# A change to a kernel

A Trainium2 kernel in Tile. Each change is traced through the code before it is run; then its result is given, and at the end why.

## The inputs

From the reference program:

~~~python
D_MODEL = 2048
BATCH = 1
SEQ = 256
DEPTH = 2
GRID_W = 64
POOL_WINDOWS = (2, 4, 8, 16)
POOL_GROUPS = 4
POOL_GROUP_W = D_MODEL // 16
POOL_W = POOL_GROUPS * POOL_GROUP_W
ATT_HEAD_DIM = 128
ATT_HEADS = (D_MODEL - POOL_W) // ATT_HEAD_DIM
ATT_KV_HEADS = 4
ATT_GROUP = ATT_HEADS // ATT_KV_HEADS
Q_W = ATT_HEADS * ATT_HEAD_DIM
KV_W = ATT_KV_HEADS * ATT_HEAD_DIM
Q_BLOCK = 128
ROPE_THETA = 10000.0
AB_IN_W = POOL_W + Q_W + 2 * KV_W
AB_OUT_W = POOL_W + Q_W
MLSTM_HEADS = 8
MLSTM_HEAD_DIM = D_MODEL // MLSTM_HEADS
MLSTM_W = MLSTM_HEADS * MLSTM_HEAD_DIM
MLSTM_CHUNK = 64
C_IN_W = 4 * MLSTM_W + 4 * MLSTM_HEADS
FORGET_BIAS = 3.0
D_FF = 5632
CONV_WIDTH = 3
NORM_EPS = 1e-6
kernel_name = "hybrid_pool_gqa_mlstm_convffn_encoder"
_drawn_inputs = setup_inputs
def setup_inputs(seed: int = 0) -> dict:
    key = jax.random.key(seed)
    ks = jax.random.split(key, 20)
    n_even = (DEPTH + 1) // 2
    n_odd = DEPTH // 2
    f32 = jnp.float32
    def dense(k, shape, fan_in):
        return jax.random.normal(k, shape, f32) * (fan_in ** -0.5)
    def gain(k, shape):
        return 1.0 + 0.02 * jax.random.normal(k, shape, f32)
    x = jax.random.normal(ks[0], (BATCH, SEQ, D_MODEL), f32)
    norm_mix = gain(ks[1], (DEPTH, D_MODEL))
    norm_ffn = gain(ks[2], (DEPTH, D_MODEL))
    w_in_ab = dense(ks[3], (n_even, D_MODEL, AB_IN_W), D_MODEL)
    pool_w = dense(ks[4], (n_even, POOL_GROUPS, POOL_GROUP_W, POOL_GROUP_W), POOL_GROUP_W)
    pool_scale = gain(ks[5], (n_even, POOL_W))
    q_norm = gain(ks[6], (n_even, ATT_HEAD_DIM))
    k_norm = gain(ks[7], (n_even, ATT_HEAD_DIM))
    w_out_ab = dense(ks[8], (n_even, AB_OUT_W, D_MODEL), AB_OUT_W)
    w_in_c = dense(ks[9], (n_odd, D_MODEL, C_IN_W), D_MODEL)
    gate_base = jnp.array([0.0, FORGET_BIAS, 0.0, FORGET_BIAS], f32)[None, :, None]
    b_gate_c = (gate_base + 0.1 * jax.random.normal(ks[10], (n_odd, 4, MLSTM_HEADS), f32)).reshape(
        n_odd, 4 * MLSTM_HEADS
    )
    h_norm_c = gain(ks[11], (n_odd, MLSTM_W))
    w_out_c = dense(ks[12], (n_odd, MLSTM_W, D_MODEL), MLSTM_W)
    w_up = dense(ks[13], (DEPTH, D_MODEL, 2 * D_FF), D_MODEL)
    conv_w = dense(ks[14], (DEPTH, CONV_WIDTH, 2 * D_FF), CONV_WIDTH)
    conv_b = 0.02 * jax.random.normal(ks[15], (DEPTH, 2 * D_FF), f32)
    w_down = dense(ks[16], (DEPTH, D_FF, D_MODEL), D_FF)
    return {
        "x": x,
        "norm_mix": norm_mix,
        "norm_ffn": norm_ffn,
        "w_in_ab": w_in_ab,
        "pool_w": pool_w,
        "pool_scale": pool_scale,
        "q_norm": q_norm,
        "k_norm": k_norm,
        "w_out_ab": w_out_ab,
        "w_in_c": w_in_c,
        "b_gate_c": b_gate_c,
        "h_norm_c": h_norm_c,
        "w_out_c": w_out_c,
        "w_up": w_up,
        "conv_w": conv_w,
        "conv_b": conv_b,
        "w_down": w_down,
    }
def setup_inputs(seed=0):
    import zlib
    import numpy as np
    out = dict(_drawn_inputs(seed))
    spreads = {}
    factors = {'pool_scale': 4.151,
     'q_norm': 8.0,
     'k_norm': 8.0,
     'h_norm_c': 23.05,
     'norm_ffn': 3.138,
     'conv_b': 3.208}
    for name, (base, spread) in spreads.items():
        noise = np.random.default_rng([zlib.crc32(name.encode()), seed]).standard_normal(out[name].shape)
        drawn = base * np.exp(spread * noise) if base else spread * noise
        out[name] = jnp.asarray(drawn.astype(out[name].dtype))
    for name, factor in factors.items():
        out[name] = (out[name] * factor).astype(out[name].dtype)
    return out
~~~

## The kernel

This version passes the check below.

~~~python
from contextlib import ExitStack
import numpy as np
import concourse.bass as bass
import concourse.tile as tile
from concourse import mybir
from concourse._compat import with_exitstack
F32 = mybir.dt.float32
F32R = mybir.dt.float32r
AF = mybir.ActivationFunctionType
ALU = mybir.AluOpType
AX = mybir.AxisListType
PSUM = bass.MemoryType.PSUM
P = 128
D = 2048
S = 256
KT = D // P
GRID_W = 64
THETA = 10000.0
EPS = 1e-6
HD = 128
HEADS = 12
KVH = 4
GROUP = HEADS // KVH
WINDOWS = (2, 4, 8, 16)
MH = 8
MD = 256
DFF = 5632
FT = DFF // P
FCH = [8, 8, 8, 8, 8, 4]
CH = 8
NEG = -1.0e30
ATT_PARTS = [[4 + h for h in range(8)], [0, 1, 2, 3], [4 + h for h in range(8, 12)]]
ML_PARTS = [list(range(12)), list(range(12, 16))]
C_GAIN = 0
C_ID = 64
C_ONE = C_ID + P
C_CONV = C_ONE + P
C_PSC = C_CONV + 2 * 88 * 4
C_HN = C_PSC + 4
NC_ALL = C_HN + 16
A_QN = 0
A_COS = A_QN + 512
A_PW = A_COS + 512
A_INV = A_PW + 512
NC_ATT = A_INV + 1024
M_MSK = 0
M_BG = M_MSK + 512
NC_ML = M_BG + 32
class Stream:
    def __init__(self, nc, wpool, spool, srcs, load_ahead, split_ahead):
        self.nc, self.wpool, self.spool, self.srcs = nc, wpool, spool, srcs
        self.la, self.sa = load_ahead, split_ahead
        self.w, self.hl = {}, {}
        self.n_load = self.n_split = self.at = 0
    def _load(self):
        i = self.n_load
        w = self.wpool.tile([P, CH * P], F32, tag="w", name=f"w{i}")
        self.nc.sync.dma_start(w, self.srcs[i])
        self.w[i] = w
        self.n_load += 1
    def _split(self):
        i = self.n_split
        w = self.w.pop(i)
        hl = self.spool.tile([P, 2, CH * P], F32R, tag="hl", name=f"hl{i}")
        self.nc.scalar.copy(hl[:, 0, :], w)
        self.nc.vector.tensor_sub(hl[:, 1, :], w, hl[:, 0, :].bitcast(F32))
        self.hl[i] = hl
        self.n_split += 1
    def ahead(self, i):
        n = len(self.srcs)
        while self.n_load < min(n, i + self.la + 1):
            if self.n_load >= self.n_split + self.la - self.sa + 1:
                self._split()
            self._load()
        while self.n_split < min(n, i + self.sa + 1):
            self._split()
    def next(self):
        i = self.at
        self.ahead(i)
        self.at += 1
        return self.hl.pop(i)
class Weave:
    def __init__(self):
        self.t, self.q = 0.0, []
    def add(self, gen, delay=0.0):
        e = [self.t + delay, gen]
        self.q.append(e)
        return e
    def _run(self, e):
        try:
            e[0] = self.t + next(e[1])
        except StopIteration:
            self.q.remove(e)
    def tick(self, dt):
        self.t += dt
        for e in self.q:
            if e[0] <= self.t:
                self._run(e)
                break
    def until(self, done):
        while self.q and not done():
            e = min(self.q, key=lambda e: e[0])
            self.t = max(self.t, e[0])
            self._run(e)
@with_exitstack
def trunk(ctx: ExitStack, tc: tile.TileContext, xT, call, catt, cml, wgate, weights, out):
    nc = tc.nc
    v, a, g, pe = nc.vector, nc.scalar, nc.gpsimd, nc.tensor
    def pool(name, bufs, **kw):
        return ctx.enter_context(tc.tile_pool(name=name, bufs=bufs, **kw))
    cp = pool("const", 1)
    xp = pool("xres", 1)
    actp = pool("act", 1)
    wp = pool("wraw", 6)
    sp = pool("wsplit", 4)
    smp = pool("small", 2)
    sm1 = pool("small1", 1)
    mmp = pool("mm", 2, space=PSUM)
    psp = pool("ps", 4, space=PSUM)
    cst = cp.tile([P, NC_ALL], F32, tag="call", name="cst")
    a.dma_start(cst[:, :C_CONV], call[:, :C_CONV])
    x = xp.tile([P, KT, S], F32, tag="x", name="x")
    st = Stream(nc, wp, sp, weights, 5, 2)
    for i in range(4):
        nc.sync.dma_start(x[:, 4 * i : 4 * i + 4, :], xT[:, 4 * i : 4 * i + 4, :])
        st.n_load < 3 and st._load()
    a.dma_start(cst[:, C_CONV:], call[:, C_CONV:])
    wv = Weave()
    ident = cst[:, C_ID : C_ID + P]
    ones = cst[:, C_ONE : C_ONE + P]
    def gain(n, k):
        c = C_GAIN + n * KT + k
        return cst[:, c : c + 1]
    def mm(out_, lhsT, rhs, start, stop):
        pe.matmul(out_, lhsT, rhs, start=start, stop=stop, skip_group_check=True)
    def rsqrt(ss, n, scale, name):
        t = smp.tile([P, n], F32, tag=f"rv{n}", name=f"rv_{name}")
        v.tensor_scalar(t, ss, scale, EPS, ALU.mult, ALU.add)
        y = smp.tile([P, n], F32, tag=f"ry{n}", name=f"ry_{name}")
        g.tensor_tensor(y, t, mhalf[:, :n], ALU.pow)
        e = smp.tile([P, n], F32, tag=f"re{n}", name=f"re_{name}")
        v.tensor_mul(e, y, y)
        v.tensor_mul(e, e, t)
        v.tensor_scalar(e, e, -0.5, 1.5, ALU.mult, ALU.add)
        v.tensor_mul(e, e, y)
        return e
    mhalf = cp.tile([P, 8], F32, tag="mhalf", name="mhalf")
    v.memset(mhalf, -0.5)
    class Norm:
        def __init__(self, n):
            self.n = n
            self.xx = actp.tile([P, KT, 2, S], F32R, tag="A", name=f"xx{n}")
            self.acc = sm1.tile([P, S], F32, tag="acc", name=f"acc{n}")
            self.done = 0
        def add(self, k, cnt):
            n = self.n
            for j in range(k, k + cnt):
                a.activation(self.xx[:, j, 0, :], x[:, j, :], AF.Copy, scale=gain(n, j))
                v.scalar_tensor_tensor(
                    self.xx[:, j, 1, :], x[:, j, :], gain(n, j),
                    self.xx[:, j, 0, :].bitcast(F32), ALU.mult, ALU.subtract)
                if self.done == 0:
                    a.activation(self.acc, x[:, j, :], AF.Square)
                else:
                    sq = smp.tile([P, S], F32, tag="sq", name=f"sq{n}_{j}")
                    a.activation(sq, x[:, j, :], AF.Square)
                    g.tensor_add(self.acc, self.acc, sq)
                self.done += 1
        def finish(self):
            n = self.n
            pt = psp.tile([P, 512], F32, tag="ps", name=f"nps{n}")
            for t in range(2):
                mm(pt[:, t : t + 1], self.acc[:, t * P : t * P + P], ones[:, 0:1], True, True)
            self.rcol = rsqrt(pt[:, 0:2], 2, 1.0 / D, f"n{n}")
            yield 2.5
            dg = smp.tile([P, 2, P], F32, tag="sq", name=f"dg{n}")
            for t in range(2):
                v.tensor_scalar_mul(dg[:, t, :], ident, self.rcol[:, t : t + 1])
            yield 1.0
            pr = psp.tile([P, 512], F32, tag="ps", name=f"npr{n}")
            mm(pr[:, 0:S], ones, dg.rearrange("p a b -> p (a b)"), True, True)
            self.R = sm1.tile([P, S], F32, tag="R", name=f"R{n}")
            v.tensor_copy(self.R, pr[:, 0:S])
        def finish_now(self):
            for _ in self.finish():
                pass
    def stat_group(act, kts, name):
        ps = mmp.tile([P, 2, 2, S], F32, tag="mm", name=name)
        stat_part(ps, act, kts, True, True)
        return ps
    def stat_part(ps, act, kts, first, last):
        n = len(kts)
        hl = None
        for i, k in enumerate(kts):
            if i % 4 == 0:
                hl = st.next()
            src = act(k)
            for m in range(2):
                c = ((i % 4) * 2 + m) * P
                mm(ps[:, m].rearrange("p a b -> p (a b)"), hl[:, 0, c : c + P],
                   src.rearrange("p a b -> p (a b)"), first and i == 0, False)
                mm(ps[:, m, 1, :], hl[:, 1, c : c + P], src[:, 0, :], False, last and i == n - 1)
            wv.tick(0.645)
    def mov_group(act, name):
        ps = mmp.tile([P, 2, 512], F32, tag="mm", name=name)
        hl = None
        for k in range(KT):
            if k % 2 == 0:
                hl = st.next()
            src = act(k)
            c = (k % 2) * 512
            for t in range(2):
                xh, xl = src[:, 0, t * P : t * P + P], src[:, 1, t * P : t * P + P]
                mm(ps[:, t, :], xh, hl[:, 0, c : c + 512], k == 0, False)
                mm(ps[:, t, :], xh, hl[:, 1, c : c + 512], False, False)
                mm(ps[:, t, :], xl, hl[:, 0, c : c + 512], False, k == KT - 1)
            wv.tick(1.29)
        return ps
    def gather(tp, ps, name):
        tb = tp.tile([P, 2, S], F32, tag="tb", name=f"tb_{name}")
        a.copy(tb, ps[:, :, 1, :])
        v.tensor_add(tb, ps[:, :, 0, :], tb)
        return tb
    def bc(ap, n):
        return ap.unsqueeze(1).to_broadcast([ap.shape[0], n, ap.shape[1]])
    def out_proj(cat, norm, tp, name, parts, ready):
        pss = [mmp.tile([P, 2, 2, S], F32, tag="mm", name=f"op{name}_{i}") for i in range(2)]
        for i, kts in enumerate(parts):
            ready(i)
            for ps in pss:
                stat_part(ps, cat, kts, i == 0, i == len(parts) - 1)
        for d2 in range(KT // 2):
            ps = pss[d2] if d2 < 2 else stat_group(cat, sum(parts, []), f"op{name}_{d2}")
            u = gather(tp, ps, f"op{name}_{d2}")
            xs = x[:, 2 * d2 : 2 * d2 + 2, :]
            g.tensor_add(xs, xs, u)
            norm.add(2 * d2, 2)
    def attention_layer(norm, nxt):
        with ExitStack() as es:
            def lp(name, bufs):
                return es.enter_context(tc.tile_pool(name=name, bufs=bufs, reuse_waits="tile"))
            kp, tp, t1p = lp("att_c", 1), lp("att_t", 2), lp("att_1", 1)
            kc = tp.tile([P, A_PW], F32, tag="rot", name="katt")
            a.dma_start(kc, catt[:, :A_PW])
            catb = [actp.tile([P, 8, 2, S], F32R, tag=f"B{i}", name=f"cat{i}") for i in range(2)]
            def cat(k):
                return catb[k // 8][:, k % 8]
            tab = kp.tile([P, 4, 2, P], F32, tag="tab", name="tab")
            for i in range(4):
                gn = kc[:, A_QN + i * P : A_QN + (i + 1) * P]
                tr = kc[:, A_COS + (i % 2) * 2 * P : A_COS + (i % 2 + 1) * 2 * P]
                g.tensor_mul(tab[:, i], tr.rearrange("p (t d) -> p t d", t=2), bc(gn, 2))
            def block(ps, ti, dst, name):
                rot = tp.tile([P, 2, 512], F32, tag="rot", name=f"rot_{name}")
                q0s, t2s = [], []
                for t in range(2):
                    q0 = tp.tile([P, 512], F32, tag="q0", name=f"q0_{name}{t}")
                    a.activation(q0, ps[:, t, :], AF.Copy, scale=norm.rcol[:, t : t + 1])
                    g.tensor_mul(rot[:, t, :].rearrange("p (h d) -> p h d", h=4),
                                 q0.rearrange("p (h d) -> p h d", h=4), bc(tab[:, ti, t], 4))
                    t2 = t1p.tile([P, 512], F32, tag=f"qt2{t}", name=f"qt2_{name}{t}")
                    q4 = q0.rearrange("p (h a b c) -> p h a b c", h=4, a=2, b=2)
                    o4 = t2.rearrange("p (h a b c) -> p h a b c", h=4, a=2, b=2)
                    gs = tab[:, ti + 1, t].rearrange("p (a b c) -> p a b c", a=2, b=2)
                    for b in range(2):
                        gb = gs[:, :, b, :].unsqueeze(1).to_broadcast([P, 4, 2, 32])
                        v.tensor_mul(o4[:, :, :, b, :], q4[:, :, :, 1 - b, :], gb)
                    q0s.append(q0)
                    t2s.append(t2)
                for t in range(2):
                    (g, v)[t].tensor_add(rot[:, t, :], rot[:, t, :], t2s[t])
                for t in range(2):
                    g.tensor_mul(q0s[t], q0s[t], q0s[t])
                yield 4.0
                ss = smp.tile([P, 8], F32, tag="qss", name=f"qss_{name}")
                def scales():
                    for t in range(2):
                        v.tensor_reduce(ss[:, 4 * t : 4 * t + 4], q0s[t].rearrange("p (h d) -> p h d", h=4),
                                        AX.X, ALU.add)
                    return rsqrt(ss, 8, 1.0 / HD, f"q{name}")
                rq = None
                if name == "k":
                    rq = scales()
                    yield 4.0
                    for t in range(2):
                        r4 = rot[:, t, :].rearrange("p (h d) -> p h d", h=4)
                        v.tensor_mul(r4, r4, rq[:, 4 * t : 4 * t + 4].unsqueeze(2).to_broadcast([P, 4, P]))
                    yield 2.5
                for h2 in range(2):
                    tr = psp.tile([P, 2, S], F32, tag="ps", name=f"tr_{name}{h2}")
                    for h in range(2):
                        for t in range(2):
                            c = (2 * h2 + h) * P
                            pe.transpose(tr[:, h, t * P : t * P + P], rot[:, t, c : c + P], ident)
                    d = dst(h2)
                    a.copy(d[:, 0], tr)
                    v.tensor_sub(d[:, 1], tr, d[:, 0].bitcast(F32))
                    if rq is None:
                        rq = scales()
                    yield 0.6
                return rq
            def head(h, qt, hh, kt, vt, rq):
                kv = h // GROUP
                sc = psp.tile([P, 2, S], F32, tag="ps", name=f"sc{h}")
                for t in range(2):
                    q_h = qt[:, 0, hh, t * P : t * P + P]
                    q_l = qt[:, 1, hh, t * P : t * P + P]
                    mm(sc[:, t, :], q_h, kt[:, 0, kv, :], t == 0, False)
                    mm(sc[:, t, :], q_h, kt[:, 1, kv, :], False, False)
                    mm(sc[:, t, :], q_l, kt[:, 0, kv, :], False, t == 1)
                mx = smp.tile([P, 2], F32, tag="mx", name=f"mx{h}")
                v.tensor_reduce(mx, sc, AX.X, ALU.max)
                sl = rq[:, :, h % 4]
                v.scalar_tensor_tensor(mx, mx, -1.0, sl, ALU.mult, ALU.mult)
                pr = tp.tile([P, 2, S], F32, tag="pr", name=f"pr{h}")
                sm = smp.tile([P, 2], F32, tag="sm", name=f"sm{h}")
                for t in range(2):
                    a.activation(pr[:, t, :], sc[:, t, :], AF.Exp, bias=mx[:, t : t + 1], scale=sl[:, t : t + 1],
                                 accum_out=sm[:, t : t + 1])
                v.reciprocal(sm, sm)
                for t in range(2):
                    a.activation(pr[:, t, :], pr[:, t, :], AF.Copy, scale=sm[:, t : t + 1])
                yield 5.0
                tr = psp.tile([P, 2, S], F32, tag="ps", name=f"ptr{h}")
                for s_ in range(2):
                    for t in range(2):
                        pe.transpose(tr[:, s_, t * P : t * P + P], pr[:, t, s_ * P : s_ * P + P], ident)
                pt = tp.tile([P, 2, 2, S], F32R, tag="pt", name=f"pt{h}")
                a.copy(pt[:, 0], tr)
                v.tensor_sub(pt[:, 1], tr, pt[:, 0].bitcast(F32))
                yield 3.5
                while "v" not in done:
                    yield 1.0
                ov = psp.tile([P, 2, S], F32, tag="ps", name=f"ov{h}")
                for s_ in range(2):
                    v_h = vt[:, 0, s_, kv * P : kv * P + P]
                    v_l = vt[:, 1, s_, kv * P : kv * P + P]
                    mm(ov[:, 0, :], v_h, pt[:, 0, s_, :], s_ == 0, False)
                    mm(ov[:, 0, :], v_h, pt[:, 1, s_, :], False, False)
                    mm(ov[:, 0, :], v_l, pt[:, 0, s_, :], False, s_ == 1)
                c = cat(4 + h)
                a.copy(c[:, 0, :], ov[:, 0, :])
                v.tensor_sub(c[:, 1, :], ov[:, 0, :], c[:, 0, :].bitcast(F32))
                done.add(h)
            def xx(k):
                return norm.xx[:, k]
            done = set()
            kt = kp.tile([P, 2, 4, S], F32R, tag="kt", name="kt")
            vt = kp.tile([P, 2, 2, 512], F32R, tag="vt", name="vt")
            def k_block(ps):
                fin = norm.finish()
                yield next(fin)
                yield from block(ps, 2, lambda h2: kt[:, :, 2 * h2 : 2 * h2 + 2, :], "k")
                yield from fin
            def q_block(ps, qb, gap):
                qt = [tp.tile([P, 2, 2, S], F32R, tag="qt", name=f"qt{qb}{i}") for i in range(2)]
                rq = yield from block(ps, 0, lambda h2: qt[h2], f"q{qb}")
                rs = smp.tile([P, 8], F32, tag="rs", name=f"rs{qb}")
                v.tensor_scalar_mul(rs, rq, HD ** -0.5)
                rs = rs.rearrange("p (t h) -> p t h", t=2)
                for hh in range(4):
                    wv.add(head(qb * 4 + hh, qt[hh // 2], hh % 2, kt, vt, rs), 1.0 + gap * hh)
            def pool_group(ps, g2):
                if g2 == 0:
                    pw = tp.tile([P, 4, P], F32, tag="rot", name="pw")
                    a.dma_start(pw.rearrange("p g d -> p (g d)"), catt[:, A_PW : A_PW + 512])
                    inv = tp.tile([P, 4, S], F32, tag="rot", name="inv")
                    a.dma_start(inv.rearrange("p g d -> p (g d)"), catt[:, A_INV:])
                    pool_c.extend((pw, inv))
                pw, inv = pool_c
                u = gather(tp, ps, f"pool{g2}")
                v.tensor_mul(u, u, bc(norm.R, 2))
                yield 0.6
                mss = []
                for j in range(2):
                    gi = 2 * g2 + j
                    w = WINDOWS[gi]
                    eng = (v, g)[gi == 2]
                    pad = tp.tile([P, S + 16], F32, tag="q0", name=f"pad{gi}")
                    g.memset(pad, 0.0)
                    g.tensor_copy(pad[:, 8 : 8 + S], u[:, j, :])
                    n, ln = 1, S + 16
                    cur = pad
                    while n < w:
                        nx = t1p.tile([P, S + 16], F32, tag=("w", f"qt2{j}")[n.bit_length() % 2],
                                      name=f"w{gi}_{n}")
                        ln -= n
                        eng.tensor_add(nx[:, :ln], cur[:, :ln], cur[:, n : n + ln])
                        cur, n = nx, 2 * n
                    o = 8 - w // 2
                    ms = tp.tile([P, S], F32, tag="pr", name=f"ms{gi}")
                    eng.tensor_mul(ms, cur[:, o : o + S], inv[:, gi])
                    eng.tensor_sub(ms, ms, u[:, j, :])
                    mss.append(ms)
                    yield 1.0
                yield 3.0
                py = psp.tile([P, 2, S], F32, tag="ps", name=f"py{g2}")
                for j in range(2):
                    gi = 2 * g2 + j
                    mm(py[:, j, :], pw[:, gi, :], mss[j], True, True)
                    ys = tp.tile([P, S], F32, tag="pr", name=f"ys{gi}")
                    a.activation(ys, py[:, j, :], AF.Copy, scale=cst[:, C_PSC + gi : C_PSC + gi + 1])
                    c = cat(gi)
                    a.copy(c[:, 0, :], ys)
                    v.tensor_sub(c[:, 1, :], ys, c[:, 0, :].bitcast(F32))
                done.add(f"pool{g2}")
            wv.add(k_block(mov_group(xx, "kproj")), 1.0)
            wv.add(q_block(mov_group(xx, "qproj0"), 0, 5.5))
            ps = mov_group(xx, "vproj")
            vf = tp.tile([P, 2, 512], F32, tag="rot", name="vf")
            for t in range(2):
                a.activation(vf[:, t, :], ps[:, t, :], AF.Copy, scale=norm.rcol[:, t : t + 1])
            a.copy(vt[:, 0], vf)
            v.tensor_sub(vt[:, 1], vf, vt[:, 0].bitcast(F32))
            done.add("v")
            for qb in (1, 2):
                wv.add(q_block(mov_group(xx, f"qproj{qb}"), qb, (5.5, 4.5)[qb - 1]))
            pool_c = []
            for g2 in range(2):
                wv.add(pool_group(stat_group(xx, list(range(KT)), f"pool{g2}"), g2))
            need = [set(range(8)), {"pool0", "pool1"}, set(range(8, 12))]
            def ready(i):
                wv.until(lambda: need[i] <= done)
            out_proj(cat, nxt, tp, "0", ATT_PARTS, ready)
    def mlstm_layer(norm, nxt):
        with ExitStack() as es:
            def lp(name, bufs):
                return es.enter_context(tc.tile_pool(name=name, bufs=bufs, reuse_waits="tile"))
            kp, tp, t1p = lp("ml_c", 1), lp("ml_t", 2), lp("ml_1", 1)
            kc = kp.tile([P, NC_ML], F32, tag="kc", name="kml")
            a.dma_start(kc, cml)
            wgf = t1p.tile([P, KT, 32], F32, tag="vf", name="wgf")
            a.dma_start(wgf, wgate)
            wg = t1p.tile([P, KT, 2, 32], F32R, tag="at", name="wg")
            a.copy(wg[:, :, 0, :], wgf)
            v.tensor_sub(wg[:, :, 1, :], wgf, wg[:, :, 0, :].bitcast(F32))
            identr = kp.tile([P, P], F32R, tag="identr", name="identr")
            a.copy(identr, ident)
            catb = [actp.tile([P, 8, 2, S], F32R, tag=f"B{i}", name=f"mcat{i}") for i in range(2)]
            def cat(k):
                return catb[k // 8][:, k % 8]
            def xx(k):
                return norm.xx[:, k]
            def gates():
                ps = psp.tile([P, 2, 2, 32], F32, tag="ps", name="gps")
                for k in range(KT):
                    src = norm.xx[:, k]
                    for t in range(2):
                        xh, xl = src[:, 0, t * P : t * P + P], src[:, 1, t * P : t * P + P]
                        first = k == 0 and t == 0
                        mm(ps[:, t].rearrange("p a b -> p (a b)"), xh,
                           wg[:, k].rearrange("p a b -> p (a b)"), first, False)
                        mm(ps[:, t, 1, :], xl, wg[:, k, 0, :], False, k == KT - 1)
                gb = kp.tile([P, 2, 32], F32, tag="gb", name="gb")
                a.copy(gb, ps[:, :, 1, :])
                v.tensor_add(gb, ps[:, :, 0, :], gb)
                gp = kp.tile([P, 2, 2, 40], F32, tag="gp", name="gp")
                v.memset(gp, 0.0)
                bg = kc[:, M_BG : M_BG + 32].rearrange("p (d i h) -> p d i h", d=2, i=2)
                for t in range(2):
                    g4 = gb[:, t, :].rearrange("p (d i h) -> p d i h", d=2, i=2)
                    for i in range(2):
                        for d in range(2):
                            v.scalar_tensor_tensor(
                                gp[:, t, i, d * 32 : d * 32 + 8], g4[:, d, i, :], norm.rcol[:, t : t + 1],
                                bg[:, d, i, :], ALU.mult, ALU.add)
                rows = psp.tile([P, 2, S], F32, tag="ps", name="rows")
                n = 0
                for i in range(2):
                    for t in range(2):
                        mm(rows[0:40, i, t * P : t * P + P], gp[:, t, i, :], ident, n == 0, n == 3)
                        n += 1
                Q = slice(0, 40)
                ra = t1p.tile([40, 4, S], F32, tag="vf", name="rows_a")
                rb = t1p.tile([40, 4, S], F32, tag="at", name="rows_b")
                la, le, ll, B, gg, M, E, on = (r[:, j, :] for r in (ra, rb) for j in range(4))
                f = rows[Q, 1, :]
                a.activation(la, f, AF.Abs)
                a.activation(le, la, AF.Exp, scale=-1.0)
                a.activation(le, le, AF.Ln, bias=1.0)
                v.scalar_tensor_tensor(ll, f, 0.0, le, ALU.min, ALU.subtract)
                v.memset(on, 1.0)
                v.memset(B, 0.0)
                v.memset(M, 0.0)
                v.tensor_tensor_scan(B[0:8], on[0:8], ll[0:8], 0.0, ALU.mult, ALU.add)
                v.tensor_tensor_scan(B[32:40, ::-1], on[32:40], ll[32:40, ::-1], 0.0, ALU.mult, ALU.add)
                v.tensor_sub(gg, rows[Q, 0, :], B)
                v.tensor_tensor_scan(M[0:8], gg[0:8], gg[0:8], 0.0, ALU.max, ALU.max)
                v.tensor_tensor_scan(M[32:40, ::-1], gg[32:40, ::-1], gg[32:40, ::-1], 0.0, ALU.max, ALU.max)
                v.tensor_add(E, B, M)
                a.activation(E, E, AF.Exp, scale=-1.0)
                gr = kp.tile([40, 2, S], F32R, tag="gr", name="gr")
                a.copy(gr[:, 0], gg)
                v.tensor_sub(gr[:, 1], gg, gr[:, 0].bitcast(F32))
                cols = psp.tile([P, 2, 2, 40], F32, tag="ps", name="cols")
                n = 0
                for j, src in enumerate((M, E)):
                    for t in range(2):
                        mm(cols[:, j, t, :], src[:, t * P : t * P + P], ident[0:40, 0:40], n == 0, n == 3)
                        n += 1
                mc = kp.tile([P, 2, 8, 2, 2], F32, tag="mc", name="mc")
                for j in range(2):
                    for t in range(2):
                        for d in range(2):
                            v.tensor_copy(mc[:, j, :, t, d], cols[:, j, t, d * 32 : d * 32 + 8])
                return gr, mc
            def scaled(ps, name, scale, hl):
                u = gather(tp, ps, name)
                v.scalar_tensor_tensor(u, u, scale, bc(norm.R, 2), ALU.mult, ALU.mult)
                if not hl:
                    return u
                r = tp.tile([P, 2, 2, S], F32R, tag=name[0] + "hl", name=f"hl_{name}")
                a.copy(r[:, 0], u)
                v.tensor_sub(r[:, 1], u, r[:, 0].bitcast(F32))
                return r
            blocks = [(0, 0, 0, P, 0), (0, 1, 0, S, P), (1, 0, 0, S, 3 * P), (1, 1, P, P, 5 * P)]
            low = kc[:, M_MSK + P : M_MSK + 2 * P]
            zlow = kc[:, M_MSK : M_MSK + 2 * P]
            upz = kc[:, M_MSK + 2 * P : M_MSK + 4 * P]
            up = kc[:, M_MSK + 2 * P : M_MSK + 3 * P]
            masks = [low, upz, zlow, up]
            def scores(h, q, kk, gr, mc):
                G = psp.tile([P, 2, S], F32, tag="ps", name=f"G{h}")
                for d in range(2):
                    r = d * 32 + h
                    sel = identr[0:40, r : r + 1].to_broadcast([40, P])
                    mm(G[:, d, :], sel, gr[:, 0], d == 0, False)
                    mm(G[:, d, :], sel, gr[:, 1], False, d == 1)
                arg = t1p.tile([P, 6 * P], F32, tag="arg", name=f"arg{h}")
                for (t, d, c, n, o), mk in zip(blocks, masks):
                    v.scalar_tensor_tensor(arg[:, o : o + n], G[:, d, c : c + n], mc[:, 0, h, t, d : d + 1],
                                           mk, ALU.subtract, ALU.min)
                a.activation(arg, arg, AF.Exp)
                qk = psp.tile([P, 2, S], F32, tag="ps", name=f"qk{h}")
                for t in range(2):
                    for e in range(2):
                        q_h, q_l = (q[:, i, e, t * P : t * P + P] for i in range(2))
                        mm(qk[:, t, :], q_h, kk[:, 0, e, :], t == 0 and e == 0, False)
                        mm(qk[:, t, :], q_h, kk[:, 1, e, :], False, False)
                        mm(qk[:, t, :], q_l, kk[:, 0, e, :], False, t == 1 and e == 1)
                den = smp.tile([P, 4], F32, tag="den", name=f"den{h}")
                for i, (t, d, c, n, o) in enumerate(blocks):
                    v.scalar_tensor_tensor(arg[:, o : o + n], qk[:, t, c : c + n], 1.0, arg[:, o : o + n],
                                           ALU.mult, ALU.mult, accum_out=den[:, i : i + 1])
                r = smp.tile([P, 4], F32, tag="denr", name=f"denr{h}")
                v.scalar_tensor_tensor(r, den, -1.0, den, ALU.mult, ALU.max)
                v.tensor_max(r, r, mc[:, 1, h].rearrange("p t d -> p (t d)"))
                v.reciprocal(r, r)
                A = t1p.tile([P, 2, S], F32, tag="Amat", name=f"A{h}")
                v.tensor_scalar_mul(A[:, 0, :], arg[:, P : 3 * P], r[:, 1:2])
                v.scalar_tensor_tensor(A[:, 0, 0:P], arg[:, 0:P], r[:, 0:1], A[:, 0, 0:P], ALU.mult, ALU.add)
                v.tensor_scalar_mul(A[:, 1, :], arg[:, 3 * P : 5 * P], r[:, 2:3])
                v.scalar_tensor_tensor(A[:, 1, P:S], arg[:, 5 * P : 6 * P], r[:, 3:4], A[:, 1, P:S],
                                       ALU.mult, ALU.add)
                tr = psp.tile([P, 2, S], F32, tag="ps", name=f"atr{h}")
                for s_ in range(2):
                    for t in range(2):
                        pe.transpose(tr[:, s_, t * P : t * P + P], A[:, t, s_ * P : s_ * P + P], ident)
                at = t1p.tile([P, 2, 2, S], F32R, tag="at", name=f"at{h}")
                a.copy(at[:, 0], tr)
                v.tensor_sub(at[:, 1], tr, at[:, 0].bitcast(F32))
                return at
            def values(h, at, vt, hh):
                av = psp.tile([P, 2, MD], F32, tag="ps", name=f"av{h}")
                for t in range(2):
                    for s_ in range(2):
                        a_h, a_l = (at[:, i, s_, t * P : t * P + P] for i in range(2))
                        vh, vl = (vt[:, i, s_, hh * MD : hh * MD + MD] for i in range(2))
                        mm(av[:, t, :], a_h, vh, t == 0 and s_ == 0, False)
                        mm(av[:, t, :], a_h, vl, False, False)
                        mm(av[:, t, :], a_l, vh, False, t == 1 and s_ == 1)
                ss = smp.tile([P, 2], F32, tag="hss", name=f"hss{h}")
                hn = t1p.tile([P, 2, MD], F32, tag="hn", name=f"hn{h}")
                for t in range(2):
                    a.activation(hn[:, t, :], av[:, t, :], AF.Square, accum_out=ss[:, t : t + 1])
                r = rsqrt(ss, 2, 1.0 / MD, f"h{h}")
                for t in range(2):
                    a.activation(hn[:, t, :], av[:, t, :], AF.Copy, scale=r[:, t : t + 1])
                return hn
            def gated(h, hn, og):
                tr = psp.tile([P, 2, S], F32, tag="ps", name=f"htr{h}")
                for e in range(2):
                    for t in range(2):
                        pe.transpose(tr[:, e, t * P : t * P + P], hn[:, t, e * P : e * P + P], ident)
                y = t1p.tile([P, 2, S], F32, tag="y", name=f"y{h}")
                for e in range(2):
                    c = C_HN + 2 * h + e
                    v.scalar_tensor_tensor(y[:, e, :], tr[:, e, :], cst[:, c : c + 1], og[:, e, :],
                                           ALU.mult, ALU.mult)
                dst = catb[h // 4][:, (2 * h) % 8 : (2 * h) % 8 + 2]
                a.copy(dst[:, :, 0, :], y)
                v.tensor_sub(dst[:, :, 1, :], y, dst[:, :, 0, :].bitcast(F32))
            gr = mc = None
            for hp in range(MH // 2):
                ps = mov_group(xx, f"mv{hp}")
                if hp == 0:
                    norm.finish_now()
                vf = t1p.tile([P, 2, 512], F32, tag="vf", name=f"mvf{hp}")
                for t in range(2):
                    a.activation(vf[:, t, :], ps[:, t, :], AF.Copy, scale=norm.rcol[:, t : t + 1])
                vt = t1p.tile([P, 2, 2, 512], F32R, tag="vt", name=f"mvt{hp}")
                a.copy(vt[:, 0], vf)
                v.tensor_sub(vt[:, 1], vf, vt[:, 0].bitcast(F32))
                if hp == 0:
                    gr, mc = gates()
                for hh in range(2):
                    h = 2 * hp + hh
                    q = scaled(stat_group(xx, list(range(KT)), f"mq{h}"), f"q{h}", MD ** -0.5, True)
                    kk = scaled(stat_group(xx, list(range(KT)), f"mk{h}"), f"k{h}", 1.0, True)
                    at = scores(h, q, kk, gr, mc)
                    hn = values(h, at, vt, hh)
                    o = scaled(stat_group(xx, list(range(KT)), f"mo{h}"), f"o{h}", 1.0, False)
                    og = t1p.tile([P, 2, S], F32, tag="og", name=f"og{h}")
                    a.activation(og, o, AF.Exp, scale=-1.0)
                    g.tensor_scalar_add(og, og, 1.0)
                    v.reciprocal(og, og)
                    gated(h, hn, og)
            out_proj(cat, nxt, tp, "1", ML_PARTS, lambda i: None)
    def ffn_layer(layer, norm, nxt):
        with ExitStack() as es:
            def lp(name, bufs):
                return es.enter_context(tc.tile_pool(name=name, bufs=bufs, reuse_waits="tile"))
            tp = lp(f"ff{layer}", 2)
            def cw(tl, j):
                c = C_CONV + layer * 88 * 4 + tl * 4 + j
                return cst[:, c : c + 1]
            def xx(k):
                return norm.xx[:, k]
            def up(f, gt, i):
                ps = stat_group(xx, list(range(KT)), f"up{layer}_{f}")
                if f == 0:
                    norm.finish_now()
                u = gather(tp, ps, f"up{layer}_{f}")
                g.tensor_mul(u, u, bc(norm.R, 2))
                y = tp.tile([P, 2, S], F32, tag="y", name=f"y{layer}_{f}")
                for j in range(2):
                    tl = f + j * FT
                    a.activation(y[:, j, :], u[:, j, :], AF.Identity, scale=cw(tl, 1), bias=cw(tl, 3))
                    v.scalar_tensor_tensor(y[:, j, 1:S], u[:, j, 0 : S - 1], cw(tl, 0), y[:, j, 1:S],
                                           ALU.mult, ALU.add)
                    v.scalar_tensor_tensor(y[:, j, 0 : S - 1], u[:, j, 1:S], cw(tl, 2), y[:, j, 0 : S - 1],
                                           ALU.mult, ALU.add)
                s_ = tp.tile([P, S], F32, tag="silu", name=f"s{layer}_{f}")
                a.activation(s_, y[:, 0, :], AF.Silu)
                v.tensor_mul(s_, s_, y[:, 1, :])
                a.copy(gt[:, i, 0, :], s_)
                v.tensor_sub(gt[:, i, 1, :], s_, gt[:, i, 0, :].bitcast(F32))
            def down_evac(u, d0, last):
                xs = x[:, d0 : d0 + 2, :]
                if last and nxt is None:
                    v.tensor_add(xs, xs, u)
                    nc.sync.dma_start(out[:, d0 : d0 + 2, :], xs)
                    return
                g.tensor_add(xs, xs, u)
                if last:
                    nxt.add(d0, 2)
            def down(c, gt, last):
                for d2 in range(KT // 2):
                    ps = stat_group(lambda k: gt[:, k], list(range(FCH[c])), f"dn{layer}_{c}_{d2}")
                    down_evac(gather(tp, ps, f"dn{layer}_{c}_{d2}"), 2 * d2, last)
            f, gts = 0, []
            for c, n in enumerate(FCH):
                gt = actp.tile([P, 8, 2, S], F32R, tag=f"B{c % 2}", name=f"g{layer}_{c}")
                gts.append(gt)
                for i in range(n):
                    up(f, gt, i)
                    f += 1
                if c:
                    down(c - 1, gts[c - 1], False)
            down(len(FCH) - 1, gts[-1], True)
    norms = [Norm(0)]
    norms[0].add(0, KT)
    norms.append(Norm(1))
    attention_layer(norms[0], norms[1])
    norms.append(Norm(2))
    ffn_layer(0, norms[1], norms[2])
    norms.append(Norm(3))
    mlstm_layer(norms[2], norms[3])
    ffn_layer(1, norms[3], None)
def _stat(w, kts):
    k = len(kts)
    t = w.reshape(k, P, 2, P)[:, :, :, :]
    return t.reshape(k // 4, 4, P, 2, P).transpose(0, 2, 1, 3, 4).reshape(k // 4, P, CH * P)
def _mov(w):
    return w.reshape(KT // 2, 2, P, 512).transpose(0, 2, 1, 3).reshape(KT // 2, P, CH * P)
def _out_chunks(w, parts):
    t = w.reshape(KT, P, D)
    def some(kts, c):
        return _stat(t[kts][:, :, c : c + 256].reshape(len(kts) * P, 256), kts)
    out = [some(kts, c) for kts in parts for c in (0, 256)]
    return np.concatenate(out + [some(sum(parts, []), c) for c in range(512, D, 256)])
def _att_chunks(w_in, w_out):
    pool_w, q_w = 512, HEADS * HD
    cols = [pool_w + q_w, pool_w, pool_w + q_w + 512, pool_w + 512, pool_w + 1024]
    a = [_mov(w_in[:, c : c + 512]) for c in cols]
    a += [_stat(w_in[:, c : c + 256], range(KT)) for c in (0, 256)]
    return np.concatenate(a), _out_chunks(w_out, ATT_PARTS)
def _ml_chunks(w_in, w_out):
    a = []
    for hp in range(MH // 2):
        a.append(_mov(w_in[:, 2 * D + hp * 512 : 2 * D + hp * 512 + 512]))
        for h in (2 * hp, 2 * hp + 1):
            for part in (0, 1, 3):
                c = part * D + h * MD
                a.append(_stat(w_in[:, c : c + 256], range(KT)))
    return np.concatenate(a), _out_chunks(w_out, ML_PARTS)
def _up_chunks(w):
    t = w.reshape(KT // 4, 4, P, 2, FT, P)
    return np.ascontiguousarray(t.transpose(4, 0, 2, 1, 3, 5)).reshape(FT * (KT // 4), P, CH * P)
def _down_chunks(w):
    out, k0 = [], 0
    for n in FCH:
        rows = w[k0 * P : (k0 + n) * P]
        out += [_stat(rows[:, c : c + 256], range(n)) for c in range(0, D, 256)]
        k0 += n
    return np.concatenate(out)
def _ffn_order():
    seq, u, d = [], 0, 0
    for c, n in enumerate(FCH):
        seq += [("u", u + i) for i in range(4 * n)]
        u += 4 * n
        if c:
            m = FCH[c - 1] // 4 * 8
            seq += [("d", d + i) for i in range(m)]
            d += m
    m = FCH[-1] // 4 * 8
    seq += [("d", d + i) for i in range(m)]
    return seq
def _constants():
    rows = S // GRID_W
    row = np.repeat(np.arange(rows), GRID_W).astype(np.float32)
    col = np.tile(np.arange(GRID_W), rows).astype(np.float32)
    half = HD // 2
    inv = (1.0 / (np.float32(THETA) ** (np.arange(0, half, 2, dtype=np.float32) / np.float32(half)))).astype(np.float32)
    ar, ac = row[:, None] * inv[None, :], col[:, None] * inv[None, :]
    ang = np.concatenate([ar, ar, ac, ac], axis=-1).astype(np.float32)
    cos, sin = np.cos(ang), np.sin(ang)
    sign = np.tile(np.repeat(np.array([-1.0, 1.0], np.float32), 32), 2)
    sin = sin * sign[None, :]
    cs = np.stack([cos.reshape(2, P, HD), sin.reshape(2, P, HD)])
    cs = cs.transpose(2, 0, 1, 3).reshape(P, 512).astype(np.float32)
    t = np.arange(S)
    cnt = np.stack([np.clip(t + w // 2, 0, S) - np.clip(t - w // 2, 0, S) for w in WINDOWS])
    invc = np.broadcast_to((np.float32(1.0) / cnt.astype(np.float32)).reshape(1, -1), (P, 4 * S))
    i = np.arange(P)
    low = np.where(i[None, :] <= i[:, None], 0.0, NEG).astype(np.float32)
    up = np.where(i[None, :] >= i[:, None], 0.0, NEG).astype(np.float32)
    z = np.zeros((P, P), np.float32)
    masks = np.concatenate([z, low, up, z], axis=1)
    return cs, invc, masks
def kernel(**inputs):
    import concourse.bacc as _bacc
    from concourse.bass_utils import run_bass_kernel_spmd as _run
    f32 = np.float32
    i = {k: np.ascontiguousarray(val) for k, val in inputs.items()}
    cs, invc, masks = _constants()
    def per_part(vec):
        return vec.reshape(-1, P).T
    gains = np.concatenate(
        [per_part(i[n][l]) for l in range(2) for n in ("norm_mix", "norm_ffn")], axis=1)
    conv = []
    for l in range(2):
        parts = [per_part(i["conv_w"][l, j]) for j in range(3)] + [per_part(i["conv_b"][l])]
        conv.append(np.stack(parts, axis=2).reshape(P, 88 * 4))
    call = np.concatenate(
        [gains, np.eye(P, dtype=f32), np.ones((P, P), f32)] + conv
        + [per_part(i["pool_scale"][0]), per_part(i["h_norm_c"][0])], axis=1)
    assert call.shape[1] == NC_ALL
    def rolled(vec):
        return vec.reshape(2, 2, 32)[:, ::-1].reshape(HD)
    def rep(vec):
        return np.broadcast_to(vec.reshape(1, -1), (P, vec.size))
    qn, kn = i["q_norm"][0], i["k_norm"][0]
    catt = np.concatenate(
        [rep(qn), rep(rolled(qn)), rep(kn), rep(rolled(kn)), cs,
         i["pool_w"][0].transpose(1, 0, 2).reshape(P, 512), invc], axis=1)
    assert catt.shape[1] == NC_ATT
    cml = np.concatenate([masks, rep(i["b_gate_c"][0])], axis=1)
    wgate = i["w_in_c"][0][:, 4 * D :].reshape(KT, P, 32).transpose(1, 0, 2)
    a_in, a_out = _att_chunks(i["w_in_ab"][0], i["w_out_ab"][0])
    m_in, m_out = _ml_chunks(i["w_in_c"][0], i["w_out_c"][0])
    arrays = {
        "xT": i["x"][0].T.reshape(KT, P, S).transpose(1, 0, 2),
        "call": call, "catt": catt, "cml": cml, "wgate": wgate,
        "a_in": a_in, "a_out": a_out, "m_in": m_in, "m_out": m_out,
    }
    for l in range(2):
        arrays[f"up{l}"] = _up_chunks(i["w_up"][l])
        arrays[f"dn{l}"] = _down_chunks(i["w_down"][l])
    arrays = {k: np.ascontiguousarray(val) for k, val in arrays.items()}
    nc = _bacc.Bacc("TRN2", target_bir_lowering=False, num_devices=1)
    t = {k: nc.dram_tensor(f"in_{k}", val.shape, F32, kind="ExternalInput").ap() for k, val in arrays.items()}
    o = nc.dram_tensor("out", (P, KT, S), F32, kind="ExternalOutput").ap()
    def chunks(name):
        return [t[name][j] for j in range(arrays[name].shape[0])]
    def ffn(l):
        u, d = chunks(f"up{l}"), chunks(f"dn{l}")
        return [(u if w == "u" else d)[j] for w, j in _ffn_order()]
    weights = chunks("a_in") + chunks("a_out") + ffn(0) + chunks("m_in") + chunks("m_out") + ffn(1)
    with tile.TileContext(nc, schedule_with_timeline_sim=True) as tc:
        trunk(tc, t["xT"], t["call"], t["catt"], t["cml"], t["wgate"], weights, o)
    r = _run(nc, [{f"in_{k}": val for k, val in arrays.items()}], core_ids=[0])
    y = r.results[0]["out"]
    return np.ascontiguousarray(y.transpose(1, 0, 2).reshape(D, S).T).reshape(1, S, D)
~~~

## The check

Each version is built for the chip and then run in the instruction-level simulator with its race detector on. The run must end, and the outputs must be finite and agree with the reference within bounds. A version can fail by a data race, a semaphore race, a deadlock, NaN or inf, wrong values, a read of memory that it has not written, or a refusal by the build. The simulator fills memory that was never written with NaN and refuses most reads of bytes that still belong to an earlier tile. Tile gives a tile its slot at its first write; tiles of one tag take their slots in the order in which the code first writes them, while other ready work may be reordered; a deadlock over slots is found when the kernel is built. The race detector takes semaphore waits and drains, with what follows from them, as order. Queue order serves between TensorE's matmuls and transposes, except in the row-tile case below; on another engine it does not order a compute instruction's write after an earlier compute instruction's read, whatever the distance. It also counts as data races, when nothing orders them, two engines on one PSUM bank and 32-partition quadrant, reads included; two matmuls from different row tiles of one tiling mode into one bank and quadrant; and two Pool instructions in which different Q7 cores both read or both write the same 16 partitions, the cores being counted from each operand's start partition. A wait on an engine's compute instruction covers its earlier compute instructions. Most reads of SBUF or PSUM bytes last written under another tensor's name are refused, padding included.

## Change 1, to the kernel above

~~~diff
--- before.py
+++ after.py
@@ -797,7 +797,7 @@
         u, d = chunks(f"up{l}"), chunks(f"dn{l}")
         return [(u if w == "u" else d)[j] for w, j in _ffn_order()]
     weights = chunks("a_in") + chunks("a_out") + ffn(0) + chunks("m_in") + chunks("m_out") + ffn(1)
-    with tile.TileContext(nc, schedule_with_timeline_sim=True) as tc:
+    with tile.TileContext(nc, linearize=True) as tc:
         trunk(tc, t["xT"], t["call"], t["catt"], t["cml"], t["wgate"], weights, o)
     r = _run(nc, [{f"in_{k}": val for k, val in arrays.items()}], core_ids=[0])
     y = r.results[0]["out"]
~~~

### Trace

1. One hunk: `schedule_with_timeline_sim=True` becomes `linearize=True` in `TileContext`. No pool, tag, shape, index or operand changes. It touches instruction order, and with it slot hand-out and the generated semaphores. The Trainium skill does not say what `linearize` does. The name reads as "keep the traced order". The test is therefore whether, in traced order, a tile's first write needs a slot whose holder has a reader traced later.

2. Tag `w`, 6 slots, la=5, sa=2. The prologue loads w0..w2. In `ahead(0)`, load 3 has 3>=0+4 false. Load 4 has 4>=4, so split 0 comes first, and split 1 precedes load 5. Split 2 follows. In `ahead(1)`, load 6 has 6>=3+4 false, and w0 is already split. From then on load i+5 takes the slot of w(i-1), which was split earlier. No wait points forward.

3. Tag `hl`, 4 slots. `ahead(i)` writes hl(i+2) into the slot of hl(i-2), whose matmuls were traced two chunks back. The last trips stop at `min(n, ...)`. This closes.

4. Tag `A`, 1 slot. xx1 is first written in `norm.add` inside `out_proj`, after the pool `stat_group`s, the last readers of xx0. `acc` and `R` follow the same pattern: `finish` reads acc0 long before `add` writes acc1. For `B0`/`B1` in the FFN, gt(c) is written after `down(c-2)` was traced. The order is consistent.

5. Tag `mm`, 2 slots, with the Weave clock. A `mov_group` lasts 16×1.29=20.64. kproj runs 0–20.64, and `k_block` is due at 21.64. Its first run is `norm.finish` and yields 2.5; at about 24.5 it reads kproj's PSUM, while qproj0 holds the other slot. vproj, from 41.28, takes kproj's slot. `q_block` 0 is added with no delay and reads its PSUM at the first tick of vproj. Each group's reader is traced before the group two later starts.

6. Tag `rot`, 2 slots, order of first writes: kc, rot_k, rot_q0, vf, rot_q1, rot_q2, pw, inv. kc is read only by the `tab` multiplies. rot_k's transposes end near 37, before vf at 61.9. rot_q0's end near 49, before rot_q1 at about 84. rot_q2 is written near 104.5 and transposed by about 110, while pw and inv come after pool0 ends at 103.2+10.3=113.5. Slots are free in time.

7. Tag `pr`, 2 slots, shared by `pr{h}`, `ms{gi}` and `ys{gi}`. In the early phase, head 0 starts near 51.6 and head 1 near 56.8. pr0's transposes are traced 5.0 after its start. At most two are open, so qb 0 closes.

8. Tag `pt`, 2 slots, with `while "v" not in done`. pt0 is written near 57 and pt1 near 62–63. v is done at 61.92, and head 0's `ov` follows within a few ticks, before pt2 near 68. The margin is thin but sufficient.

9. Can `pr` be overcommitted inside `pool_group`? The loop does `ms = tp.tile(..., tag="pr")` for j=0 and j=1 and keeps both in `mss`, so both slots are held. The final loop traces `mm(py[:,0], pw, mss[0])`, then ys0, then `mm(py[:,1], pw, mss[1])`, then ys1. ys0 takes ms0's slot after its matmul, and ys1 takes ms1's or ys0's. Alone this works with two slots.

10. Heads run in the same window. `q_block` 2 starts near 103.85, with ticks of 0.645. It yields 4.0, runs h2=0 and h2=1, and adds heads 8–11 with delays 1.0, 5.5, 10.0 and 14.5. They start near 110.7, 115.2, 119.7 and 124.2. `pool_group` 0 is added at 113.5 and first runs near 114.2. It writes ms0 near 114.8–115.5 and ms1 about 1.3–2 later, then yields 1.0 and 3.0, so the `py` matmuls are traced near 121–122.

11. The holders in that window are as follows. pr8 is written near 111 and transposed near 116. ms0 is written near 115, so both slots are held. pr9 is written near 115.5–116 and needs pr8's slot, which leaves ms0 and pr9. ms1, near 117, then needs a third slot. ms0 is read only at `mm(py[:, 0, :], ...)` near 121, and pr9 only at its transposes, 5.0 after its start, near 120.5. Both readers are traced after ms1's write. Independently, pr10 near 120 is written while ms0 and ms1 are both still unread. Tick rounding of ±1 does not remove the overlap.

12. With a reordering scheduler, pr9's transposes move ahead of ms1's write. They depend only on pr9 and a `ps` slot. In traced order, ms1's `eng.tensor_mul` on VectorE (gi=1) waits for a release that follows instructions placed after it. No placement in that order gives it a slot, and a slot deadlock is found at build.

13. The remaining places close quickly. The mLSTM and FFN layers use no Weave tasks. The mLSTM layer's 1-slot tag `vf` runs wgf, vf0, rows_a: wgf's readers precede vf0, and vf0's readers precede rows_a. Data dependencies and PSUM flags are unchanged, and Tile still emits the waits.

14. The only fault found is the `pr` overcommit between `pool_group` and heads 9–10. It is fixed by the trace and is met at build, before any run. It rests on `linearize` holding traced order strictly. If the option still lets ready work pass a blocked write, the version passes. The forecast is a deadlock found by the build.

Verdict before the run: it deadlocks (chance of passing: 17 in 100).

### Result

The version deadlocked.

~~~text
DeadlockException: Deadlock detected!
Tile ms1_1524 (needed by I-1525, InstTensorTensor from kernel.py::392) is waiting for a slot of tag 'pr' of pool 'att_t' (bufs=2); all of that tag's slots are held by ms0_1501, pr8_1455.
If the tiles on a line above must be live at the same time, raise bufs= for their tag or give some of them another tag.
  line 800, in kernel: with tile.TileContext(nc, linearize=True) as tc:
~~~

## Trying a fix

Step 11 found this fault; only the holder differs: the message names `pr8` beside `ms0` on tag `pr` (`bufs=2`) when `ms1` is first written, since head 8 was still untransposed. The `ys` tiles share that exposure. A repair must take every `pool_group` tile off `pr`.

~~~diff
--- before.py
+++ after.py
@@ -372,5 +372,4 @@
                 v.tensor_mul(u, u, bc(norm.R, 2))
                 yield 0.6
-                mss = []
                 for j in range(2):
                     gi = 2 * g2 + j
@@ -389,8 +388,7 @@
                         cur, n = nx, 2 * n
                     o = 8 - w // 2
-                    ms = tp.tile([P, S], F32, tag="pr", name=f"ms{gi}")
-                    eng.tensor_mul(ms, cur[:, o : o + S], inv[:, gi])
-                    eng.tensor_sub(ms, ms, u[:, j, :])
-                    mss.append(ms)
+                    cs = cur[:, o : o + S]
+                    eng.tensor_mul(cs, cs, inv[:, gi])
+                    eng.tensor_sub(u[:, j, :], cs, u[:, j, :])
                     yield 1.0
                 yield 3.0
@@ -398,6 +396,6 @@
                 for j in range(2):
                     gi = 2 * g2 + j
-                    mm(py[:, j, :], pw[:, gi, :], mss[j], True, True)
-                    ys = tp.tile([P, S], F32, tag="pr", name=f"ys{gi}")
+                    mm(py[:, j, :], pw[:, gi, :], u[:, j, :], True, True)
+                    ys = u[:, j, :]
                     a.activation(ys, py[:, j, :], AF.Copy, scale=cst[:, C_PSC + gi : C_PSC + gi + 1])
                     c = cat(gi)
~~~

The product now stays in `cur`, used up before the next yield, and the difference and `ys` replace halves of `u` already consumed. Only heads take `pr`, and at most two are open. Tag `tb` holds just the two `u` tiles until `out_proj` gathers, so its two slots suffice, and no space is added. The main risk is a later traced-order wait that the first deadlock hid; the recounted tags show none. Chance of passing: 85 in 100.

The patched version passed the check.

The run confirms that traced order is workable once the pool path leaves `pr`; the patched version was not run on a chip. The patch cures the fault, keeps `linearize=True` and adds no tile. The `ys` hunk was not tested alone. "Only the holder differs" is too strong: step 11's times were off too. "The `ys` tiles share that exposure" and "must" overreach: of the heads' tiles only pr9 was still unread at the first group's `py` matmuls, and none at the second's.

## Why change 1 failed

The rule comes from the message: a first write needs a free slot of its tag. `linearize` is not defined in the printed code; both results fit traced order being kept, so a release placed behind the blocked write cannot help it. The same lines stand in the passing kernel, where `schedule_with_timeline_sim=True` may reorder ready work, so head 8's transposes likely ran before the blocked write.

On a chip. The build stops while the instructions are being ordered, so no program exists and nothing reaches a chip.

The trace in hindsight. The forecast was right. Steps 9 and 11 decided it, but one holder was wrong. Step 10 overlooked heads 5–7 ahead in the queue: `q_block` 2 "starts near 103.85" is 105.135, and heads "near 110.7, 115.2" start at 113.52 and 117.39. Step 11: pr9 "near 115.5–116" is 117.39, after ms1 at 116.745; pr8 "transposed near 116" is 119.325; "leaves ms0 and pr9" is ms0 and pr8; pr10 "near 120" is due at 121.585, after the `py` matmuls at 121.26. Step 12's "pr9's transposes" are pr8's.

Smaller: step 7's "56.8" is 58.05; step 8's "62–63" and "68" are 64.50 and 70.95; step 6's "37" and "104.5" are 38.70 and 105.135; step 10's "119.7 and 124.2" are 121.905 and 127.71; step 11's "near 120.5" for pr9's transposes is 122.55.

Step 14's "heads 9–10" misses head 8. Step 13's "remaining places close" misses pool group 1: on the same clock ms3 comes at 128.355 while ms2 and pr11 are both unread. The patched version takes that group off `pr` as well. Steps 1 and 14 guessed at `linearize`; the result settles that later work did not pass the blocked write.

To carry over. When a change removes the scheduler's freedom to reorder, list for each tag, above all one shared by interleaved generators, the traced position of every first write and last access, and check that live tiles never exceed `bufs`. Run the interleaver's queue tick by tick, older tasks included.
